# A change to a kernel

A Trainium2 kernel in Tile. Each change is traced through the code before it is run; then its result is given, and at the end why.

## The inputs

From the reference program:

~~~python
D_MODEL = 1024
BATCH = 1
SEQ = 1024
DEPTH = 1
D_MIX = 1024
POOL_WINDOWS = (2, 4, 8, 16)
POOL_WIDTH = 512
POOL_GROUP = POOL_WIDTH // len(POOL_WINDOWS)
N_HEADS = 8
N_KV_HEADS = 2
HEAD_DIM = 64
ATTN_WIDTH = N_HEADS * HEAD_DIM
KV_WIDTH = N_KV_HEADS * HEAD_DIM
N_IDX_HEADS = 8
IDX_DIM = 64
TOPK_MAX = 256
ROPE_THETA = 10000.0
Q_BLOCK = 128
EPS = 1e-6
SPLITS = (POOL_WIDTH, POOL_WIDTH, ATTN_WIDTH, KV_WIDTH, KV_WIDTH, ATTN_WIDTH,
          N_IDX_HEADS * IDX_DIM, IDX_DIM, N_IDX_HEADS)
D_IN_PROJ = 2888
DEPTH_2 = 2
N_MIXERS = 2
EXPAND = 2
D_INNER = EXPAND * D_MODEL
GLA_HEADS = 4
GLA_KEY_DIM = D_MODEL // 2
GLA_DK = GLA_KEY_DIM // GLA_HEADS
GLA_DV = D_INNER // GLA_HEADS
GLA_GATE_RANK = 16
GLA_GATE_TAU = 16.0
GLA_CHUNK = 64
GLA_IN = 2 * GLA_KEY_DIM + 2 * D_INNER + GLA_GATE_RANK
S5_GROUP = 16
S5_GROUPS = D_INNER // S5_GROUP
S5_STATE = 64
S5_DT_MIN = 1e-3
S5_DT_MAX = 1e-1
S5_IN = 2 * D_INNER
N_GLA = (DEPTH_2 + 1) // 2
N_S5 = DEPTH_2 // 2
def setup_inputs(seed=0):
    out = dict(first_inputs(seed))
    for name, value in second_inputs(seed + 1).items():
        if name != "x":
            out[name + "_2"] = value
    return out
def setup_inputs(seed=0):
    import zlib
    import numpy as np
    out = dict(_drawn_inputs(seed))
    spreads = {}
    factors = {'b_ada': 4.151,
     'q_norm_w': 8.0,
     'k_norm_w': 8.0,
     'gla_norm_2': 5.698,
     'gla_head_gain_2': 36.222,
     's5_norm_2': 47.412,
     's5_lam_re_2': 64.0,
     's5_lam_im_2': 23.845,
     's5_log_dt_2': 26.487,
     's5_b_re_2': 42.552,
     's5_b_im_2': 42.296,
     's5_c_re_2': 42.152,
     's5_c_im_2': 42.688,
     's5_b_glu_2': 60.053,
     'final_norm_2': 31.843}
    for name, (base, spread) in spreads.items():
        noise = np.random.default_rng([zlib.crc32(name.encode()), seed]).standard_normal(out[name].shape)
        drawn = base * np.exp(spread * noise) if base else spread * noise
        out[name] = __import__('jax').numpy.asarray(drawn.astype(out[name].dtype))
    for name, factor in factors.items():
        out[name] = (out[name] * factor).astype(out[name].dtype)
    return out
~~~

## The kernel

This version passes the check below. Parts that the changes do not touch are left out, as marked.

~~~python
from collections import deque
from contextlib import ExitStack
import numpy as np
import concourse.bass as bass
import concourse.tile as tile
from concourse import mybir
from concourse.masks import make_identity
F = mybir.dt.float32
R = mybir.dt.float32r
I32 = mybir.dt.int32
I16 = mybir.dt.int16
U16 = mybir.dt.uint16
BF = mybir.dt.bfloat16
AF = mybir.ActivationFunctionType
OP = mybir.AluOpType
# ... lines 16 to 18 left out
S = 1024
D = 1024
P = 128
NST = S // P
# ... lines 23 to 27 left out
def f32(ap):
    return ap.bitcast(F)
def row_bcast(ap, n, parts=P):
    return bass.AP(tensor=ap.tensor, offset=ap.offset, ap=[[0, parts], [1, n]])
class WStream:
    RING = 6
# ... lines 34 to 39 left out
        self.tiles = {}
# ... lines 41 to 45 left out
        self.gate = {}
        self.lo_of = {}
        self.hi_eng = ["act"]
        self.lo_eng = ["pool"]
    def put(self, kk, n, src, gate=None, lo=None):
        i = len(self.pieces)
        self.pieces.append((kk, n, src))
        if lo is not None:
            self.lo_of[i] = lo
        if gate is not None:
            self.gate[i] = gate
        return i
    def add(self, parts, kk, n):
        step = max(1, 1024 // n)
        ids = []
# ... lines 61 to 80 left out
    def pump(self, n=1):
        for _ in range(n):
            self.ahead()
            i = self.n_split
            if i >= self.n_dma or not (i in self.extra or i < self.released + self.RING):
                return
            kk, w, src = self.pieces[i]
            pool = self.extra.get(i, self.pool)
            hi = pool.tile([P, kk, w], R, name="whi")
            lo = pool.tile([P, kk, w], R, name="wlo")
            self.tiles[i] = (hi, lo)
            raw = self.raws.pop(i)
            self.n_split += 1
            if isinstance(src, tuple):
                for t, ap in zip((hi, lo), src):
                    self.g.nc.sync.dma_start(f32(t), ap)
                continue
            self.g.copy(self.hi_eng[i % len(self.hi_eng)], hi, raw)
            self.g.sub(self.lo_of.get(i, self.lo_eng[i % len(self.lo_eng)]), lo, raw, f32(hi))
        self.ahead()
    def take(self, ids):
        while self.n_split <= ids[-1]:
            n = self.n_split
            self.pump(1)
            assert self.n_split > n, "the ring is full"
        return [self.tiles[i] for i in ids]
# ... lines 107 to 109 left out
class G:
    def __init__(self, tc, A, ctx):
# ... lines 112 to 114 left out
        self.cst = ctx.enter_context(tc.tile_pool(name="cst", bufs=1))
        self.ps = ctx.enter_context(tc.tile_pool(name="ps", bufs=4, space=PSUM))
        self.psb = ctx.enter_context(tc.tile_pool(name="psb", bufs=2, space=PSUM))
        self.dram = ctx.enter_context(tc.tile_pool(name="dram", bufs=1, space=DRAM))
        self.ws = WStream(self, ctx)
    def bank(self):
        return self.ps.tile([P, 512], F, name="mm")
    def big(self):
        return self.psb.tile([P, 1024], F, name="big")
    def copy(self, eng, out, in_):
        nc = self.nc
        if eng == "act":
            nc.scalar.copy(out, in_)
        elif eng == "dve":
            nc.vector.tensor_copy(out, in_)
        else:
            nc.gpsimd.tensor_copy(out, in_)
    def tt(self, eng, out, a, b, op):
        e = self.nc.vector if eng == "dve" else self.nc.gpsimd
        e.tensor_tensor(out, a, b, op)
    def sub(self, eng, out, a, b):
        self.tt(eng, out, a, b, OP.subtract)
    def mm3(self, out, lhs, rhs, start, stop):
        nc = self.nc
        nc.tensor.matmul(out, lhsT=lhs[0], rhs=rhs[0], start=start, stop=False)
        nc.tensor.matmul(out, lhsT=lhs[0], rhs=rhs[1], start=False, stop=False)
        nc.tensor.matmul(out, lhsT=lhs[1], rhs=rhs[0], start=False, stop=stop)
    def rsqrt(self, pool, out, ssq, n, scale):
        nc = self.nc
        v = pool.tile([P, n], F, name=f"rs_v{n}", bufs=2 if n == 1 else 1)
        h = pool.tile([P, n], F, name=f"rs_h{n}", bufs=2 if n == 1 else 1)
        t = pool.tile([P, n], F, name=f"rs_t{n}", bufs=2 if n == 1 else 1)
        if n <= 4:
            nc.gpsimd.tensor_scalar(v, ssq, scale, EPS, op0=OP.mult, op1=OP.add)
            nc.gpsimd.tensor_tensor(h, v, self.mhalf[:, :n], OP.pow)
            nc.vector.tensor_tensor(t, h, h, OP.mult)
            nc.vector.tensor_tensor(t, t, v, OP.mult)
            nc.vector.scalar_tensor_tensor(t, t, -3.0, h, op0=OP.add, op1=OP.mult)
            nc.vector.tensor_scalar(out, t, -0.5, None, op0=OP.mult)
            return
        nc.vector.tensor_scalar(v, ssq, scale, EPS, op0=OP.mult, op1=OP.add)
        nc.vector.tensor_scalar(h.bitcast(I32), v.bitcast(I32), 1, None, op0=OP.logical_shift_right)
        nc.vector.tensor_scalar(out.bitcast(I32), h.bitcast(I32), -1.0, float(0x5F3759DF - 0x80000000),
                                op0=OP.mult, op1=OP.add)
        nc.vector.tensor_scalar(h, v, 0.5, None, op0=OP.mult)
        for _ in range(3):
            nc.vector.tensor_tensor(t, out, out, OP.mult)
            nc.vector.tensor_tensor(t, t, h, OP.mult)
            nc.vector.scalar_tensor_tensor(out, t, -1.5, out, op0=OP.add, op1=OP.mult)
# ... lines 164 to 168 left out
def load_vectors(g):
# ... lines 170 to 179 left out
    g.ident = g.cst.tile([P, P], F, name="ident")
# ... lines 181 to 185 left out
    ps = g.bank()
# ... lines 187 to 196 left out
    for half in range(2):
# ... lines 198 to 208 left out
def gemm_nat(g, hT, st, W, n, ps, rel=None):
# ... lines 210 to 219 left out
def gemm_tr(g, hT, half, W, c0, m, ps, rel=None):
# ... lines 221 to 236 left out
def block1(g, ctx_out):
    nc, tc, A, ws = g.nc, g.tc, g.A, g.ws
# ... lines 239 to 242 left out
    def pool(stack, name, bufs=1, side="left"):
        return stack.enter_context(tc.tile_pool(name=name, bufs=bufs, side=side, reuse_waits="tile"))
# ... lines 245 to 258 left out
    hpool = pool(hp, "b1h", side="right")
# ... lines 260 to 263 left out
    with ExitStack() as ph:
# ... lines 265 to 267 left out
        def load_x(i):
            nc.sync.dma_start(xn[:, 2 * i:2 * i + 2, :],
                              x[i * 256:(i + 1) * 256, :].rearrange("(t p) d -> p t d", p=P))
# ... lines 271 to 277 left out
        acc = sp.tile([P, 2 * D], F, name="acc")
# ... lines 279 to 285 left out
        def norm_x(half):
            sl = slice(half * 4, half * 4 + 4)
            for i in range(half * 4, half * 4 + 4):
                jk = sp.tile([P, D], BF, name="jk")
# ... lines 290 to 312 left out
        for half in range(2):
# ... lines 314 to 333 left out
    per = pool(bp, "b1per")
# ... lines 335 to 362 left out
    def norm_scale(pl, src, nh, dst, name):
        sq = pl.tile([P, nh, 64], F, name=name, bufs=1)
        nc.scalar.activation(sq, src, AF.Square)
        ss = pl.tile([P, nh], F, name=f"hss{nh}")
        nc.vector.tensor_reduce(ss, sq, axis=AX.X, op=OP.add)
# ... lines 368 to 382 left out
    W = ws.take(pk)
    for st in range(NST):
        ps = g.bank()
# ... lines 386 to 401 left out
    def key_index():
# ... lines 403 to 407 left out
        for half in range(2):
            hs = slice(half * 4, half * 4 + 4)
# ... lines 410 to 419 left out
    def keys():
        k3 = [kv[:, :, h * 64:h * 64 + 64] for h in range(2)]
        ss = sp.tile([P, 2, NST], F, name="kss", bufs=1)
# ... lines 423 to 453 left out
    def evac_qi(st, ps):
        t2 = sp.tile([P, 8, 64], F, name="qt2", bufs=1)
# ... lines 456 to 462 left out
    def tr_q(hl, dst, engs):
        ps = g.big()
        for i in range(8):
            nc.tensor.transpose(ps[:, i * P:(i + 1) * P].bitcast(R), hl[:, i].rearrange("p a b -> p (a b)"), g.identr)
        pv = ps.rearrange("p (h s) -> p h s", h=8)
# ... lines 468 to 488 left out
    W = ws.take(pqi)
# ... lines 490 to 494 left out
    for n in range(len(order) + 2):
        gs = gemm_steps(W, order[n], 512, ps := g.bank()) if n < len(order) else iter(())
# ... lines 497 to 509 left out
        for _ in gs:
# ... lines 511 to 516 left out
    for _ in kg:
# ... lines 518 to 524 left out
    def topk():
        th = tp.tile([P, 6], F, name="tkth")
        cnt = tp.tile([P, 6], F, name="tkc")
        above = tp.tile([P, 6], F, name="tka")
        inc = tp.tile([P, 6], F, name="tki")
        top = tp.tile([P, 6], F, name="tkh")
        jk = tp.tile([P, S], BF, name="tkg")
# ... lines 532 to 590 left out
        for _ in range(n):
# ... lines 592 to 609 left out
        nc.scalar.activation(m, a, AF.Copy, scale=1.0 / w)
# ... lines 611 to 615 left out
        for half in range(2):
# ... lines 617 to 623 left out
    for gi in (3, 2, 1, 0):
        W = ws.take(pug[gi])
# ... lines 626 to 645 left out
    def evac_q(st, ps):
        src = qpl.tile([P, 8, 64], F, name="qsrc")
        pv = ps.rearrange("p (h j) -> p h j", h=8)
# ... lines 649 to 652 left out
        t2 = qpl.tile([P, 8, 64], F, name="qt2")
# ... lines 654 to 663 left out
    W = ws.take(pq)
    ws.lo_eng = ["dve"]
    pend = deque()
    for st in range(NST):
        ps = g.bank()
# ... lines 669 to 674 left out
    W = ws.take(pga)
    ws.lo_eng = ["pool"]
    for st in range(NST):
        ps = g.bank()
# ... lines 679 to 686 left out
    for _ in tk_gen:
# ... lines 688 to 693 left out
    with ExitStack() as ph:
# ... lines 695 to 704 left out
        for c in range(4):
            cs = slice(c * 256, c * 256 + 256)
# ... lines 707 to 769 left out
        def values(i):
# ... lines 771 to 773 left out
            hs = slice(hp_ * 2, hp_ * 2 + 2)
# ... lines 775 to 789 left out
            def pv(j, pt):
# ... lines 791 to 823 left out
        def out_block(b):
# ... lines 825 to 844 left out
            rst = ap.tile([P, 1], F, name="rst")
# ... lines 846 to 849 left out
        def run(gens):
            gens = [ge for ge in gens if ge is not None]
# ... lines 852 to 868 left out
def pool_of(g, stack, name, bufs=1, side="left"):
    return stack.enter_context(g.tc.tile_pool(name=name, bufs=bufs, side=side, reuse_waits="tile"))
# ... lines 871 to 883 left out
def exp_exact(g, pl, out, x, w):
# ... lines 885 to 896 left out
    for i in range(1, 8):
        f *= i
        coefs.append(1.0 / f)
    horner(nc, out, r, coefs[::-1])
    nc.vector.tensor_scalar(m, n, -126.0, 127.0, op0=OP.max, op1=OP.min)
    nc.vector.tensor_tensor(n, n, m, OP.subtract)
# ... lines 903 to 906 left out
def sincos_exact(g, pl, sn, cs, x, w):
# ... lines 908 to 933 left out
    for out, one, other, step in ((sn, a, b, 0.0), (cs, b, a, 1.0)):
# ... lines 935 to 942 left out
def s5_tables(g):
    g.w_mat = g.dram.tile([P, P, P], F, name="w_mat")
    g.v_mat = g.dram.tile([2, P, P, P], F, name="v_mat")
    g.kp_d = g.dram.tile([P, 16, 240], F, name="kp_d")
    g.scan_d = g.dram.tile([2, P, P], F, name="scan_d")
def s5_prep(g, side):
    nc, A = g.nc, g.A
    NG, GQ, GN = 128, 32, 4
    whole = ExitStack()
    pl = pool_of(g, whole, "prep", side=side)
    part = ExitStack()
    pa = pool_of(g, part, "prepa", side=side)
# ... lines 955 to 980 left out
    cs = pa.tile([P, 64], F, name="cs")
    sincos_exact(g, pa, sn, cs, bb, 64)
# ... lines 983 to 987 left out
    nc.vector.tensor_tensor(Lr[:, 1, :], er, cs, OP.mult)
    nc.vector.tensor_tensor(Li[:, 1, :], er, sn, OP.mult)
    t1 = pa.tile([P, 4, 64], F, name="lt1")
    for m in (1, 2, 4):
# ... lines 992 to 996 left out
        nc.vector.tensor_tensor(t1[:, :m], ai, bi, OP.mult)
        nc.vector.tensor_tensor(outr, outr, t1[:, :m], OP.subtract)
        nc.vector.tensor_tensor(outi, ar, bi, OP.mult)
        nc.vector.tensor_tensor(t1[:, :m], ai, br, OP.mult)
        nc.vector.tensor_tensor(outi, outi, t1[:, :m], OP.add)
# ... lines 1002 to 1005 left out
    t2 = pa.tile([P, 64], F, name="lt2")
    nr = pa.tile([P, 64], F, name="nr")
    nc.vector.tensor_tensor(den, lre, lre, OP.mult)
    nc.vector.tensor_tensor(t2, lim, lim, OP.mult)
    nc.vector.tensor_tensor(den, den, t2, OP.add)
# ... lines 1011 to 1014 left out
    nc.vector.tensor_tensor(t2, Li[:, 1, :], lim, OP.mult)
    nc.vector.tensor_tensor(co[:, 0], co[:, 0], t2, OP.add)
# ... lines 1017 to 1019 left out
    nc.vector.tensor_tensor(t2, nr, lim, OP.mult)
    nc.vector.tensor_tensor(co[:, 3], co[:, 3], t2, OP.subtract)
# ... lines 1022 to 1025 left out
    ps = g.bank()
    for i in range(2):
        nc.tensor.transpose(ps[:, i * P:(i + 1) * P], co[:, 2 * i:2 * i + 2, :].rearrange("p a b -> p (a b)"), g.ident)
    nc.tensor.transpose(ps[0:16, 256:384], dnat, g.ident)
    nc.vector.tensor_copy(ctb, ps[:, 0:256].rearrange("p (a g) -> p a g", a=2))
    nc.vector.tensor_copy(dT, ps[0:16, 256:384])
    for k in range(9):
        ps = g.bank()
        for i, b0 in enumerate((1, 4, 0, 2)):
            nc.tensor.transpose(ps[:, i * P:(i + 1) * P], nat[:, k, b0:b0 + 2, :].rearrange("p a b -> p (a b)"), g.ident)
        nc.scalar.copy(tab[:, :, k, :], ps.rearrange("p (i g) -> p i g", i=4))
        yield
    nc.sync.dma_start(g.scan_d[0], tab[:, 2, 8, :])
    sM = pa.tile([P, P], F, name="sM")
    nc.gpsimd.tensor_scalar(sM, tab[:, 3, 8, :], -1.0, 1.0, op0=OP.mult, op1=OP.mult)
    nc.sync.dma_start(g.scan_d[1], sM)
    part.close()
    pb = pool_of(g, whole, "prepb", side=side)
    def load(q):
        qs = slice(q * GQ, q * GQ + GQ)
        Bst = pb.tile([P, GQ, 16], F, name="Bst")
        Bsw = pb.tile([P, GQ, 16], F, name="Bsw")
# ... lines 1048 to 1051 left out
        for j, nm in enumerate(("s5_c_re_2", "s5_c_im_2")):
            c = pb.tile([P, 4, P], F, name=f"Cn{j}")
# ... lines 1054 to 1056 left out
            Cn.append(c)
        return Bst, Bsw, Cn
    nxt = load(0)
    yield
    for q in range(NG // GQ):
        qs = slice(q * GQ, q * GQ + GQ)
        Bst, Bsw, Cn = nxt
        B1 = pb.tile([P, GQ, 16], F, name="B1")
        B2 = pb.tile([P, GQ, 16], F, name="B2")
# ... lines 1066 to 1071 left out
        for j in range(2):
            ps = g.bank()
            for a in range(4):
                nc.tensor.transpose(ps[:, a * P:(a + 1) * P], Cn[j][:, a, :], g.ident)
            C = pb.tile([P, GQ, 16], F, name=f"C{j}")
            nc.scalar.copy(C.rearrange("p g o -> p (g o)"), ps)
            CC.append(C)
# ... lines 1079 to 1081 left out
        nc.gpsimd.tensor_tensor(B2, B2, Bsw, OP.subtract)
        dd = pb.tile([16, GQ, 16], F, name="dd")
        nc.gpsimd.tensor_tensor(dd, g.ident[0:16, 0:16][:, None, :].to_broadcast([16, GQ, 16]),
                                dT[:, qs, None].to_broadcast([16, GQ, 16]), OP.mult)
        yield
        def first(g0):
            gs = slice(g0, g0 + GN)
            gg = slice(q * GQ + g0, q * GQ + g0 + GN)
            vc = pb.tile([P, GN, 9, 16], F, name="vc", bufs=2)
            vt = pb.tile([P, GN, 9, 16], F, name="vt")
            for out, C, ty in ((vc, CC[0], 0), (vt, CC[1], 1)):
                nc.vector.tensor_tensor(out, C[:, gs, None, :].to_broadcast([P, GN, 9, 16]),
# ... lines 1094 to 1096 left out
            wsb = pb.tile([P, GN, 8, 16], F, name="wsb", bufs=2)
            wt = pb.tile([P, GN, 8, 16], F, name="wt")
            for out, Bm, ty in ((wsb, B1, 2), (wt, B2, 3)):
                tk = tab[:, ty, 0:8, gg][:, ::-1, :]
                nc.gpsimd.tensor_tensor(out, Bm[:, gs, None, :].to_broadcast([P, GN, 8, 16]),
# ... lines 1102 to 1107 left out
        for g0 in range(0, GQ, GN):
            gs = slice(g0, g0 + GN)
            gg = slice(q * GQ + g0, q * GQ + g0 + GN)
            vc, wsb = made
            if g0 + GN < GQ:
                made = first(g0 + GN)
                yield
            vh = pb.tile([P, GN, 8, 16], R, name="vh")
            vl = pb.tile([P, GN, 8, 16], R, name="vl")
            nc.scalar.copy(vh, vc[:, :, 1:9, :])
            nc.gpsimd.tensor_tensor(vl, vc[:, :, 1:9, :], f32(vh), OP.subtract)
            for i, v in enumerate((vh, vl)):
                nc.sync.dma_start(g.v_mat[i, :, gg, :], f32(v).rearrange("p g k o -> p g (k o)"))
            kt = pb.tile([16, GN, P], F, name="ktl")
            ps = g.bank()
            for i in range(GN):
                nc.tensor.matmul(ps[0:16, i * P:(i + 1) * P], lhsT=B1[:, g0 + i, :],
                                 rhs=vc[:, i, 0:8, :].rearrange("p k o -> p (k o)"), start=True, stop=True)
            nc.scalar.copy(kt, ps[0:16].rearrange("p (a b) -> p a b", a=GN))
            nc.vector.tensor_tensor(kt[:, :, 0:16], kt[:, :, 0:16], dd[:, gs, :], OP.add)
            nc.sync.dma_start(g.kp_d[gg, :, 112:240].rearrange("g i x -> i g x"), kt)
            ps = g.bank()
            for i in range(GN):
                nc.tensor.transpose(ps[:, i * P:(i + 1) * P], wsb[:, i].rearrange("p t i -> p (t i)"), g.ident)
            wo = pb.tile([P, GN, P], F, name="wo")
            nc.scalar.copy(wo, ps.rearrange("p (a b) -> p a b", a=GN))
            nc.sync.dma_start(g.w_mat[:, gg, :], wo)
            if g0 == GN and q + 1 < NG // GQ:
                nxt = load(q + 1)
            yield
    whole.close()
    g.prep_steps = None
def gla(g, xn2, xstack, prep):
    nc, tc, A, ws = g.nc, g.tc, g.A, g.ws
# ... lines 1142 to 1147 left out
    pv = [ws.add([wcols(1024 + i * 512, 512)], 8, 512) for i in range(4)]
# ... lines 1149 to 1153 left out
    z_d = g.dram.tile([4, S, 512], F, name="gz_d")
    hp = ExitStack()
    hpool = pool_of(g, hp, "glh")
    hT = (hpool.tile([P, 8, S], R, name="h_hi"), hpool.tile([P, 8, S], R, name="h_lo"))
    build_hT(g, xn2, hT, g.col("gla_norm_2"))
    xstack.close()
    pp = ExitStack()
    zpp = pool_of(g, pp, "glz", bufs=2)
    dp = ExitStack()
    spp = pool_of(g, dp, "glw", bufs=2)
    prep_gen = prep("right")
    def step(n=1):
        for _ in range(n):
            next(prep_gen, None)
# ... lines 1168 to 1172 left out
    W = ws.take(pr)
    for half in range(2):
        ps = g.bank()
        gemm_tr(g, hT, half, W, 0, 16, ps[0:16], pr if half else None)
        nc.scalar.copy(rT[:, half * 512:half * 512 + 512], ps[0:16])
        ws.pump(1)
    rmask = spp.tile([P, S], BF, name="rmask", bufs=1)
    nc.gpsimd.memset(rmask, 1.0)
    nc.gpsimd.memset(rmask.rearrange("p (c t) -> p c t", t=64)[:, :, 0:1], 0.0)
    def decay(h):
        la = spp.tile([P, S], F, name="la", bufs=1)
        for half in range(2):
            sl = slice(half * 512, half * 512 + 512)
            ps = g.bank()
# ... lines 1187 to 1193 left out
            nc.vector.tensor_tensor(la[:, sl], la[:, sl], e, OP.subtract)
        nc.vector.tensor_tensor_scan(la, rmask, la, 0.0, OP.mult, OP.add)
        nc.sync.dma_start(b_d[h], la)
    for i in range(2):
        W = ws.take(pqk[i])
        for h in range(4):
            for half in range(2):
                ps = g.bank()
                gemm_tr(g, hT, half, W, h * P, P, ps, pqk[i] if h == 3 and half else None)
                st_ = zpp.tile([P, 512], F, name="stg", bufs=3)
                g.copy("act" if half else "dve", st_, ps)
                nc.sync.dma_start(q_d[i, h, :, half * 512:half * 512 + 512], st_)
                ws.pump(1)
# ... lines 1207 to 1209 left out
    dp.close()
    cp = ExitStack()
    core_pools = []
    def open_core():
        for _ in prep_gen:
            pass
        core_pools.append(pool_of(g, cp, "gll", bufs=2, side="right"))
        t = load(0, 0)
        yield
        yield from prep_unit(0, 0, t)
    core_gen = iter(())
    def load(h, half):
        t = {}
        sl = slice(half * 512, half * 512 + 512)
# ... lines 1224 to 1227 left out
    def load_vz(h, st):
        sl = slice(st * P, (st + 1) * P)
# ... lines 1230 to 1232 left out
        nc.sync.dma_start(z, z_d[h, sl, :])
        return v, z
    def split_v(v, eng):
        hi = wk2.tile([P, 512], R, name="vh")
        lo = wk2.tile([P, 512], R, name="vl")
        nc.scalar.copy(hi, v)
        g.sub(eng, lo, v, f32(hi))
        return hi, lo
    def prep_unit(h, half, t):
# ... lines 1242 to 1257 left out
        nc.gpsimd.tensor_tensor(c8(ek), c8(bc)[:, :, 63:64].to_broadcast([P, 8, 64]), c8(bc), OP.subtract)
# ... lines 1259 to 1263 left out
        def split(nm, src, eng, bufs=2):
            hi = core_pools[0].tile([P, 512], R, name=nm + "h", bufs=bufs)
            lo = core_pools[0].tile([P, 512], R, name=nm + "l", bufs=bufs)
            nc.scalar.copy(hi, src)
# ... lines 1268 to 1282 left out
        ps = g.bank()
        for p in range(4):
            nc.tensor.transpose(ps[:, p * P:(p + 1) * P], ek[:, p * P:(p + 1) * P], g.ident)
        ke = (core_pools[0].tile([P, 512], R, name="keh"), core_pools[0].tile([P, 512], R, name="kel"))
        nc.scalar.copy(ke[0], ps)
        nc.vector.tensor_tensor(ke[1], ps, f32(ke[0]), OP.subtract)
        u["ke"] = ke
        yield
        ps = g.bank()
        for p in range(4):
            for e, lh in ((0, "kg"), (1, "kk")):
                o = slice(p * P + e * 64, p * P + e * 64 + 64)
                g.mm3(ps[:, o], [a[:, p * P:(p + 1) * P] for a in u[lh]], [a[:, o] for a in u["qg"]], True, True)
        am = core_pools[0].tile([P, 512], F, name="am", bufs=1)
        nc.scalar.copy(am, ps)
# ... lines 1298 to 1304 left out
    def core(h, st, v, z):
        u = res[h, st // 4]
        p = st % 4
        sl = slice(p * P, (p + 1) * P)
        pb = g.big()
        pk, po = pb[:, 0:512], pb[:, 512:1024]
        if st < NST - 1:
            g.mm3(pk, [a[:, sl] for a in u["ke"]], v, True, True)
        g.mm3(po, [a[:, sl] for a in u["am"]], v, True, st == 0)
        yield
        if st > 0:
            g.mm3(po, [a[:, sl] for a in u["qp"]], st8["S"][1:], False, True)
        if st < NST - 1:
# ... lines 1318 to 1324 left out
            nc.scalar.copy(Shi, Sf)
# ... lines 1326 to 1328 left out
        rst = wk2.tile([P, 1], F, name="rst")
        y = wk2.tile([P, 512], F, name="y")
        nc.scalar.activation(y, po, AF.Square, accum_out=ssq)
        g.rsqrt(wk2, rst, ssq, 1, 1.0 / 512)
        nc.vector.scalar_tensor_tensor(y, po, rst, z, op0=OP.mult, op1=OP.mult)
        yield
        ps = g.bank()
        for j in range(4):
            nc.tensor.transpose(ps[:, j * P:(j + 1) * P], y[:, j * P:(j + 1) * P], g.ident)
        yh = wk2.tile([P, 4, P], R, name="yh")
        yl = wk2.tile([P, 4, P], R, name="yl")
        pv_ = ps.rearrange("p (a b) -> p a b", a=4)
        nc.scalar.copy(yh, pv_)
        nc.vector.tensor_tensor(yl, pv_, f32(yh), OP.subtract)
        yield
        if st == 0:
            if h > 0:
                ws.release(pwo[h - 1])
            st8["W"] = ws.take(pwo[h])
        for nh in range(2):
            cs = slice(nh * 512, nh * 512 + 512)
            ps = g.bank()
            for j in range(4):
                g.mm3(ps, (yh[:, j], yl[:, j]), [a[:, 0, cs] for a in st8["W"][j]], j == 0, j == 3)
            nc.vector.tensor_tensor(xacc[:, st, cs], xacc[:, st, cs], ps, OP.add)
        if h == 3:
            nc.sync.dma_start(g.x3_d[st * P:(st + 1) * P, :], xacc[:, st, :])
            ssq = wk2.tile([P, 1], F, name="ssq")
            rst = wk2.tile([P, 1], F, name="rst")
            jk = wk2.tile([P, D], BF, name="y")
            nc.scalar.activation(jk, xacc[:, st, :], AF.Square, accum_out=ssq)
            g.rsqrt(wk2, rst, ssq, 1, 1.0 / D)
            nc.vector.tensor_scalar(xacc[:, st, :], xacc[:, st, :], rst, None, op0=OP.mult)
    for kind, pw, dst in ((0, pv, v_d), (1, pz, z_d)):
        for h in range(4):
            W = ws.take(pw[h])
            if kind == 1 and h == 3:
                core_gen = open_core()
            for st in range(NST):
                ps = g.bank()
                gemm_nat(g, hT, st, W, 512, ps, pw[h] if st == NST - 1 else None)
                st_ = zpp.tile([P, 512], F, name="stg", bufs=3)
                if kind == 0:
                    g.copy("act" if st % 2 else "dve", st_, ps)
                else:
                    nc.scalar.activation(st_, ps, AF.Silu)
                    g.tt("dve", st_, st_, gain, OP.mult)
                nc.sync.dma_start(dst[h, st * P:(st + 1) * P, :], st_)
                ws.pump(1)
                step(1 if (h * NST + st) % 4 else 2)
                next(core_gen, None)
    for _ in core_gen:
        pass
    pp.close()
    hp.close()
    outs = ExitStack()
    xacc = pool_of(g, outs, "xacc").tile([P, NST, D], F, name="xacc")
    nc.sync.dma_start(xacc, g.x2_d.rearrange("(t p) d -> p t d", p=P))
    wp = ExitStack()
    wk2 = pool_of(g, wp, "glk", bufs=2)
# ... lines 1389 to 1394 left out
    nxt = load(*units[1])
    gens = deque()
    def turn():
        first = list(gens)
        if len(first) == 4:
            first.append(first.pop(0))
        for ge in first:
            if next(ge, 0) == 0:
                gens.remove(ge)
    pg = iter(())
    for n, (h, st) in enumerate(items):
        if st % 4 == 0:
            for _ in pg:
                pass
            ui = n // 4 + 1
            pg = prep_unit(*units[ui], nxt) if ui < len(units) else iter(())
            nxt = load(*units[ui + 1]) if ui + 1 < len(units) else None
        gens.append(core(h, st, vs.pop(n), vz.pop(n)[1]))
        if n + 1 < len(items):
            vs[n + 1] = split_v(vz[n + 1][0], "pool" if n % 2 else "dve")
        turn()
        next(pg, None)
        if n + 2 < len(items):
            vz[n + 2] = load_vz(*items[n + 2])
        next(pg, None)
        ws.pump(1)
    while gens:
        turn()
    ws.release(pwo[3])
    wp.close()
    cp.close()
    return xacc, outs
def s5(g, xn3, xstack, out):
    nc, A, ws = g.nc, g.A, g.ws
    w_in = A["s5_w_in_2"][0]
    w_glu = A["s5_w_glu_2"][0]
    w_out = A["s5_w_out_2"][0]
    NO = 16
    LAG = 2
    u_d = g.dram.tile([8, 16, P, P], F, name="su_d")
    z_d = g.dram.tile([NO, P, S], F, name="sz_d")
# ... lines 1436 to 1442 stand in the diff
    hpool = pool_of(g, hp, "s5h", side="right")
    hT = (hpool.tile([P, 8, S], R, name="h_hi"), hpool.tile([P, 8, S], R, name="h_lo"))
    build_hT(g, xn3, hT, g.col("s5_norm_2"), perm=True)
    xstack.close()
    xp = ExitStack()
    X = pool_of(g, xp, "s5x").tile([P, P, P], F, name="X")
    nc.gpsimd.memset(X[:, 0], 0.0)
    def octet(o):
        return slice(o * 8, o * 8 + 8)
    def put_u(o):
        return ws.put(8, P, [((slice(None),) * 3, u_d.rearrange("t i g c -> (t i) g c")[:, octet(o), :])],
                      gate=lambda: spilled[o])
    def put_T(o):
        kp = g.kp_d
        src = []
        for t in range(8):
            src.append(((slice(t * 16, t * 16 + 16), slice(None), slice(None)),
                        bass.AP(tensor=kp.tensor, offset=kp.offset + o * 8 * 3840 + (7 - t) * 16,
                                ap=[[240, 16], [3840, 8], [1, P]])))
# ... lines 1462 to 1467 stand in the diff
    for i in range(NO + LAG):
        first.append(("u" if i < NO else "z", i % NO, put_cols(w_in, 8, i * P)))
# ... lines 1470 to 1486 stand in the diff
        stage = stg.tile([P, S], F, name="w4")
        project(W, stage, ids)
        for j in range(8):
            nc.sync.dma_start(u_d[:, :, o * 8 + j, :].rearrange("t i c -> i t c"),
                              stage[j * 16:j * 16 + 16, :].rearrange("p (t c) -> p t c", t=8))
        spilled[o] = True
# ... lines 1493 to 1499 stand in the diff
        ps = g.big()
        for j in range(8):
            g.mm3(ps[:, j * P:(j + 1) * P], [a[:, j, :] for a in W], [a[:, j, :] for a in U], True, True)
        nc.vector.tensor_copy(X[:, 1:P, octet(o)], ps.rearrange("p (g n) -> p n g", g=8)[:, 0:P - 1, :])
        ps = g.big()
        for j in range(8):
            g.mm3(ps[:, j * P:(j + 1) * P], [a[:, j, :] for a in U], [a[:, j, :] for a in T], True, True)
        ws.release(ids)
        yp = stg.tile([P, 8, 8, 16], F, name="w4")
# ... lines 1509 to 1539 stand in the diff
    y_hi = ypool.tile([P, NO, 512], R, name="y_hi")
    y_lo = ypool.tile([P, NO, 512], R, name="y_lo")
# ... lines 1542 to 1581 stand in the diff
    def load_y(pair):
        sl = slice(pair * 2, pair * 2 + 2)
        t = stg.tile([P, 2, 512], F, name="w4")
        nc.sync.dma_start(t, y_d[sl].rearrange("e p c -> p e c"))
        g.copy("act" if pair % 2 else "dve", y_hi[:, sl], t)
        g.sub("pool" if pair % 2 else "dve", y_lo[:, sl], t, f32(y_hi[:, sl]))
    qp = ExitStack()
    qpool = pool_of(g, qp, "s5q")
    q_hi = qpool.tile([P, NO, 512], R, name="q_hi")
    q_lo = qpool.tile([P, NO, 512], R, name="q_lo")
    fn = qpool.tile([P, D], F, name="fn")
# ... lines 1593 to 1611 stand in the diff
                if k == 8:
                    ws.release(pglu[half][e][:1])
                    ws.pump(1)
# ... lines 1615 to 1634 stand in the diff
                for nh in range(2):
# ... lines 1636 to 1660 stand in the diff
        g = G(tc, A, ctx)
        g.x2_d = g.dram.tile([S, D], F, name="x2_d")
        g.x3_d = g.dram.tile([S, D], F, name="x3_d")
        with tc.manual_schedule():
            load_vectors(g)
            s5_tables(g)
            xs = ExitStack()
            xn2 = block1(g, xs)
            xacc, outs = gla(g, xn2, xs, lambda side: s5_prep(g, side))
            s5(g, xacc, outs, A["out"])
_INS = [
    "x", "c", "norm_w", "w_ada", "b_ada", "w_in", "q_norm_w", "k_norm_w", "w_pool", "pool_scale", "w_out",
    "gla_norm_2", "gla_w_in_2", "gla_w_gate_up_2", "gla_b_gate_2", "gla_head_gain_2", "gla_w_out_2", "s5_norm_2",
    "s5_w_in_2", "s5_lam_re_2", "s5_lam_im_2", "s5_log_dt_2", "s5_b_re_2", "s5_b_im_2", "s5_c_re_2", "s5_c_im_2",
    "s5_d_2", "s5_w_glu_2", "s5_b_glu_2", "s5_w_out_2", "final_norm_2",
]
def _shape_tables():
    half = 32
    freqs = (10000.0 ** (-np.arange(half, dtype=np.float32) / half)).astype(np.float32)
    ang = np.arange(S, dtype=np.float32)[:, None] * freqs[None]
    c = np.cos(ang).astype(np.float32)
    s = np.sin(ang).astype(np.float32)
    t = np.arange(1, 17, dtype=np.float32)
    inv = np.stack([1.0 / np.minimum(t, w) for w in (2, 4, 8, 16)]).astype(np.float32)
    return {"rope_cos": np.concatenate([c, c], 1), "rope_sin": np.concatenate([-s, s], 1), "inv_count": inv}
def kernel(**inputs):
    import concourse.bacc as _bacc
    from concourse.bass_utils import run_bass_kernel_spmd as _run
    nc = _bacc.Bacc("TRN2", target_bir_lowering=False, num_devices=1)
    arrays, A = {}, {}
    given = {name: inputs[name] for name in _INS}
    given.update(_shape_tables())
    for name, value in given.items():
        a = np.ascontiguousarray(value)
        arrays[f"in_{name}_dram"] = a
        A[name] = nc.dram_tensor(f"in_{name}_dram", a.shape, mybir.dt.from_np(a.dtype), kind="ExternalInput").ap()
    A["out"] = nc.dram_tensor("out_0_dram", (1, S, D), F, kind="ExternalOutput").ap()
    with tile.TileContext(nc) as tc:
        model_kernel(tc, A)
    r = _run(nc, [arrays], core_ids=[0])
    return r.results[0]["out_0_dram"]
~~~

## The check

Each version is built for the chip and then run in the instruction-level simulator with its race detector on. The run must end, and the outputs must be finite and agree with the reference within bounds. A version can fail by a data race, a semaphore race, a deadlock, NaN or inf, wrong values, a read of memory that it has not written, or a refusal by the build. The simulator fills memory that was never written with NaN and refuses most reads of bytes that still belong to an earlier tile. Tile gives a tile its slot at its first write; tiles of one tag take their slots in the order in which the code first writes them, while other ready work may be reordered; a deadlock over slots is found when the kernel is built.

## Change 1, to the kernel above

~~~diff
--- before.py
+++ after.py
@@ -1436,7 +1436,7 @@
     yp_d = g.dram.tile([NO, P, S], F, name="syp_d")
     y_d = g.dram.tile([NO, P, 512], F, name="sy_d")
     spilled = [False] * NO
-    scanned = [False]
+    scanned = [False, False]
     sp = ExitStack()
     stg = pool_of(g, sp, "s5s", bufs=3, side="right")
     hp = ExitStack()
@@ -1462,6 +1462,8 @@
         return ws.put(8, P, src)
     def put_m(m, o):
         return ws.put(8, P, [((slice(None),) * 3, m[:, octet(o), :])])
+    def put_V(o):
+        return ws.put(8, P, (g.v_mat[0, :, octet(o), :], g.v_mat[1, :, octet(o), :]))
     def put_cols(w, nk, c0):
         return [ws.put(8, P, [((slice(None),) * 3, g.kview(w, k0 * P, 8, c0, P))]) for k0 in range(0, nk, 8)]
     first = []
@@ -1470,17 +1472,19 @@
         if i >= LAG:
             first.append(("x", i - LAG, [put_u(i - LAG), put_m(g.w_mat, i - LAG), put_T(i - LAG)]))
     second = [(i, put_cols(w_in, 8, 2048 + i * P)) for i in range(LAG, NO)]
-    third = [[ws.put(8, P, X[:, :, octet(o)].rearrange("p n g -> p g n"), gate=lambda: scanned[0]),
-              ws.put(8, P, (g.v_mat[0, :, octet(o), :], g.v_mat[1, :, octet(o), :]))] for o in range(NO)]
+    NA = 5
+    third = [[put_V(o),
+              ws.put(8, P, X[:, :, octet(o)].rearrange("p n g -> p g n"), gate=lambda o=o: scanned[o >= NA])]
+             for o in range(NO)]
     pglu, pout = [], []
     for half in range(2):
         pglu.append([put_cols(w_glu, 16, e * P) for e in range(NO)])
         pout.append([ws.put(1, S, [((slice(None),) * 3, g.kview(w_out, k * P, 1, 0, S))]) for k in range(16)])
-    def project(W, stage, ids):
+    def project(W, stage, ids, silu=False):
         for half in range(2):
             ps = g.bank()
             gemm_tr(g, hT, half, W, 0, P, ps, ids if half else None)
-            g.copy("act", stage[:, half * 512:half * 512 + 512], ps)
+            nc.scalar.activation(stage[:, half * 512:half * 512 + 512], ps, AF.Silu if silu else AF.Copy)
             ws.pump(1)
     def do_u(o, ids):
         W = ws.take(ids)
@@ -1493,7 +1497,7 @@
     def do_z(i, ids):
         W = ws.take(ids)
         stage = stg.tile([P, S], F, name="w4")
-        project(W, stage, ids)
+        project(W, stage, ids, True)
         nc.sync.dma_start(z_d[i], stage)
     def do_x(o, ids):
         U, W, T = ws.take(ids)
@@ -1509,31 +1513,42 @@
         nc.scalar.copy(yp.rearrange("c t g o -> c g t o"), ps.rearrange("c (g t o) -> c g t o", g=8, t=8))
         nc.sync.dma_start(yp_d[o], yp.rearrange("c t g o -> c (t g o)"))
         ws.pump(2)
-    def scan():
-        t1 = hpool.tile([P, P], F, name="sc1")
-        t2 = hpool.tile([P, P], F, name="sc2")
-        LM = hpool.tile([P, 2, P], F, name="scLM")
-        nc.sync.dma_start(LM, g.scan_d.rearrange("a p g -> p a g"))
+    LM = hpool.tile([P, 2, P], F, name="scLM")
+    nc.sync.dma_start(LM, g.scan_d.rearrange("a p g -> p a g"))
+    def scan(g0, g1):
+        gs = slice(g0, g1)
+        t1 = hpool.tile([P, g1 - g0], F, name="sc1")
+        t2 = hpool.tile([P, g1 - g0], F, name="sc2")
         for n in range(2, P):
-            nc.vector.tensor_tensor(t2[0:64], X[64:128, n - 1], LM[64:128, 1], OP.mult)
-            nc.vector.tensor_tensor(t2[64:128], X[0:64, n - 1], LM[0:64, 1], OP.mult)
-            nc.vector.tensor_tensor(t1, X[:, n - 1], LM[:, 0], OP.mult)
-            nc.vector.tensor_tensor(t2, t2, X[:, n], OP.add)
-            nc.vector.tensor_tensor(X[:, n], t1, t2, OP.add)
+            nc.vector.tensor_tensor(t2[0:64], X[64:128, n - 1, gs], LM[64:128, 1, gs], OP.mult)
+            nc.vector.tensor_tensor(t2[64:128], X[0:64, n - 1, gs], LM[0:64, 1, gs], OP.mult)
+            nc.vector.tensor_tensor(t1, X[:, n - 1, gs], LM[:, 0, gs], OP.mult)
+            nc.vector.tensor_tensor(t2, t2, X[:, n, gs], OP.add)
+            nc.vector.tensor_tensor(X[:, n, gs], t1, t2, OP.add)
             yield
     ws.hi_eng, ws.lo_eng = ["act"], ["pool", "dve", "dve"]
+    sgen = scan(0, NA * 8)
     for kind, i, ids in first:
         {"u": do_u, "x": do_x, "z": do_z}[kind](i, ids)
-    sgen = scan()
-    per = -(-(P - 2) // len(second))
+        if kind == "x" and i >= NA:
+            for _ in range(-(-(P - 2) // (NO - NA))):
+                next(sgen, None)
+    for _ in sgen:
+        pass
+    scanned[0] = True
+    sgen = scan(NA * 8, P)
+    per = -(-(P - 2) // (len(second) - 1))
     ws.hi_eng, ws.lo_eng = ["act"], ["pool"]
+    early = []
     for i, ids in second:
+        if i == NO - 1:
+            for o in range(2):
+                early.append(stg.tile([P, 8, P], F, name="w4"))
+                nc.sync.dma_start(early[o], yp_d[o].rearrange("c (t x) -> c t x", t=8))
         do_z(i, ids)
         for _ in range(per):
             next(sgen, None)
-    for _ in sgen:
-        pass
-    scanned[0] = True
+    scanned[1] = True
     hp.close()
     yp = ExitStack()
     ypool = pool_of(g, yp, "s5y", side="right")
@@ -1542,40 +1557,48 @@
     wpool = pool_of(g, xp, "s5w", bufs=2)
     ypend = deque()
     def load_yp(o):
-        t = stg.tile([P, 8, P], F, name="w4")
-        nc.sync.dma_start(t, yp_d[o].rearrange("c (t x) -> c t x", t=8))
-        return t
+        for t, y in enumerate((y_hi, y_lo)):
+            nc.sync.dma_start(f32(y[:, o]), yp_d[o, :, t * 512:t * 512 + 512])
     def y_out():
         o, ya = ypend.popleft()
-        for half in range(2):
+        pb = g.big()
+        for t in range(8):
+            nc.tensor.transpose(pb[:, t * P:(t + 1) * P], ya[:, t], g.ident)
+        nc.scalar.copy(y_hi[:, o], pb[:, 0:512])
+        nc.vector.tensor_tensor(y_lo[:, o], pb[:, 0:512], f32(y_hi[:, o]), OP.subtract)
+        stage = wpool.tile([P, 512], F, name="w2")
+        nc.vector.tensor_copy(stage, pb[:, 512:1024])
+        nc.sync.dma_start(y_d[o], stage)
+    AHEAD = 3
+    ws.hi_eng, ws.lo_eng = ["act"], ["pool"]
+    for o in range(2, AHEAD):
+        load_yp(o)
+    ws.pump(ws.RING)
+    for o in range(NO):
+        V, X_ = ws.take(third[o])
+        ya = early[o] if o < 2 else stg.tile([P, 8, P], F, name="w4")
+        for a in range(2):
             ps = g.bank()
-            for t in range(4):
-                nc.tensor.transpose(ps[:, t * P:(t + 1) * P], ya[:, half * 4 + t], g.ident)
-            if half == 0:
-                nc.scalar.copy(y_hi[:, o], ps)
-                nc.vector.tensor_tensor(y_lo[:, o], ps, f32(y_hi[:, o]), OP.subtract)
-            else:
-                stage = wpool.tile([P, 512], F, name="w2")
-                nc.vector.tensor_copy(stage, ps)
-                nc.sync.dma_start(y_d[o], stage)
-    ws.hi_eng, ws.lo_eng = ["act"], ["pool"]
-    nxt = load_yp(0)
-    for o in range(NO):
-        X_, V = ws.take(third[o])
-        ps = g.big()
-        for j in range(8):
-            g.mm3(ps[:, j * P:(j + 1) * P], [a[:, j, :] for a in X_], [a[:, j, :] for a in V], True, True)
+            for j in range(4):
+                g.mm3(ps[:, j * P:(j + 1) * P], [b[:, a * 4 + j, :] for b in X_], [b[:, a * 4 + j, :] for b in V],
+                      True, True)
+            yh = ya[:, :, a * 64:a * 64 + 64]
+            y4 = yh.rearrange("c t (g o) -> c t g o", g=4)
+            pv = ps.rearrange("c (g t o) -> c t g o", g=4, t=8)
+            for b, y in enumerate((y_hi, y_lo)):
+                ts = slice(b * 4, b * 4 + 4)
+                part = y4[:, ts]
+                if o >= 2:
+                    part = f32(y[:, o]).rearrange("c (t g o) -> c t g o", t=4, g=8)[:, :, a * 4:a * 4 + 4]
+                nc.vector.tensor_tensor(y4[:, ts], part, pv[:, ts], OP.add)
+            nc.scalar.activation(yh, yh, AF.Gelu_apprx_tanh)
         ws.release(third[o])
-        ya = nxt
-        if o + 1 < NO:
-            nxt = load_yp(o + 1)
-        y4 = ya.rearrange("c t (g o) -> c t g o", g=8)
-        nc.vector.tensor_tensor(y4, y4, ps.rearrange("c (g t o) -> c t g o", g=8, t=8), OP.add)
-        nc.scalar.activation(ya, ya, AF.Gelu_apprx_tanh)
         if ypend:
             y_out()
         ypend.append((o, ya))
-        ws.pump(2)
+        ws.pump(3)
+        if o + AHEAD < NO:
+            load_yp(o + AHEAD)
     y_out()
     xp.close()
     ws.hi_eng, ws.lo_eng = ["act"], ["pool", "dve"]
@@ -1593,19 +1616,53 @@
     nc.sync.dma_start(fn, row_bcast(A["final_norm_2"], D))
     x3v = g.x3_d.rearrange("(c t) d -> t c d", t=8)
     outv = out[0].rearrange("(c t) d -> t c d", t=8)
+    def load_z(half, e):
+        t = stg.tile([P, 2, 512], F, name="w4")
+        nc.sync.dma_start(t[:, 1], z_d[e, :, half * 512:half * 512 + 512])
+        return t
+    def gate(e, t):
+        nc.vector.tensor_tensor(t[:, 0], f32(y_hi[:, e]), f32(y_lo[:, e]), OP.add)
+        g.tt("dve" if e % 2 else "pool", t[:, 0], t[:, 0], t[:, 1], OP.mult)
+    def finish(row, a, jk):
+        ss = qpool.tile([P, 1], F, name="fss", bufs=2)
+        rst = qpool.tile([P, 1], F, name="frs", bufs=2)
+        nc.scalar.activation(jk, a, AF.Square, accum_out=ss)
+        yield
+        g.rsqrt(qpool, rst, ss, 1, 1.0 / D)
+        nc.vector.scalar_tensor_tensor(a, a, rst, fn, op0=OP.mult, op1=OP.mult)
+        nc.sync.dma_start(outv[row], a)
+    def accumulators():
+        acc = []
+        for tq in range(4):
+            if tq < 2:
+                a = g.big()
+                acc.append([a[:, 0:512], a[:, 512:]])
+            else:
+                acc.append([g.bank(), g.bank()])
+        return acc
+    def load_x(row):
+        x4 = stg.tile([P, D], F, name="w4")
+        nc.sync.dma_start(x4, x3v[row])
+        return x4
+    def add_x(x4, a):
+        for nh in range(2):
+            cs = slice(nh * 512, nh * 512 + 512)
+            nc.vector.tensor_tensor(x4[:, cs], x4[:, cs], a[nh], OP.add)
+    def late(tiles, acc):
+        for tq in (2, 3, 0, 1):
+            if tq < 2:
+                tiles[tq] = load_x(tq)
+                yield
+                add_x(tiles[tq], acc[tq])
+            yield from finish(tq, tiles[tq], g.bank().bitcast(BF))
+            yield
+    fp = ExitStack()
+    rest = iter(())
+    zs = deque([load_z(0, 0)])
     for half in range(2):
         hs = slice(half * 512, half * 512 + 512)
-        def gate(e):
-            t = stg.tile([P, 2, 512], F, name="w4")
-            nc.sync.dma_start(t[:, 1], z_d[e, :, hs])
-            nc.vector.tensor_tensor(t[:, 0], f32(y_hi[:, e]), f32(y_lo[:, e]), OP.add)
-            g.tt("pool", t[:, 0], t[:, 0], t[:, 1], OP.mult)
-            nc.scalar.activation(t[:, 1], t[:, 1], AF.Sigmoid)
-            g.tt("dve", t[:, 0], t[:, 0], t[:, 1], OP.mult)
-            return t
-        nxt = gate(0)
+        gate(0, zs[0])
         for e in range(NO):
-            t = nxt
             W = ws.take(pglu[half][e][:1])
             ps = g.bank()
             for k in range(16):
@@ -1615,20 +1672,21 @@
                     W = ws.take(pglu[half][e][1:])
                 g.mm3(ps, [a[:, k % 8, :] for a in W[0]], (y_hi[:, k], y_lo[:, k]), k == 0, k == 15)
             ws.release(pglu[half][e][1:])
+            ws.pump(2)
+            t = zs.popleft()
             if e + 1 < NO:
-                nxt = gate(e + 1)
+                zs.append(load_z(half, e + 1))
+                gate(e + 1, zs[0])
             nc.scalar.activation(t[:, 1], ps, AF.Sigmoid, bias=g.col("s5_b_glu_2")[:, e:e + 1])
             g.tt("dve", t[:, 0], t[:, 0], t[:, 1], OP.mult)
             nc.scalar.copy(q_hi[:, e], t[:, 0])
             g.sub("dve", q_lo[:, e], t[:, 0], f32(q_hi[:, e]))
-            ws.pump(1)
-        acc = []
-        for tq in range(4):
-            if tq < 2:
-                a = g.big()
-                acc.append([a[:, 0:512], a[:, 512:]])
-            else:
-                acc.append([g.bank(), g.bank()])
+            next(rest, None)
+        acc = accumulators()
+        if half == 1:
+            yp.close()
+            x4 = pool_of(g, fp, "s5f", side="right").tile([P, 5, D], F, name="x4")
+            nc.sync.dma_start(x4[:, 0:4], x3v[4:8].rearrange("t c d -> c t d"))
         for k in range(16):
             W = ws.take(pout[half][k:k + 1])[0]
             for tq in range(4):
@@ -1636,25 +1694,30 @@
                     g.mm3(acc[tq][nh], [a[:, k, tq * P:(tq + 1) * P] for a in (q_hi, q_lo)],
                           [a[:, 0, nh * 512:nh * 512 + 512] for a in W], k == 0, k == 15)
             ws.release(pout[half][k:k + 1])
-            ws.pump(1)
+            ws.pump(2)
             if half == 0 and k < 8:
                 load_y(k)
-        for tq in range(4):
-            x4 = stg.tile([P, D], F, name="w4")
-            nc.sync.dma_start(x4, x3v[half * 4 + tq])
-            ss = qpool.tile([P, 2], F, name="fss")
-            for nh in range(2):
-                cs = slice(nh * 512, nh * 512 + 512)
-                nc.vector.tensor_tensor(x4[:, cs], x4[:, cs], acc[tq][nh], OP.add)
-                nc.scalar.activation(acc[tq][nh], x4[:, cs], AF.Square, accum_out=ss[:, nh:nh + 1])
-            s1 = qpool.tile([P, 1], F, name="fs1")
-            rst = qpool.tile([P, 1], F, name="frs")
-            nc.vector.tensor_tensor(s1, ss[:, 0:1], ss[:, 1:2], OP.add)
-            g.rsqrt(qpool, rst, s1, 1, 1.0 / D)
-            nc.vector.scalar_tensor_tensor(x4, x4, rst, fn, op0=OP.mult, op1=OP.mult)
-            nc.sync.dma_start(outv[half * 4 + tq], x4)
+            if half == 0 and k == 12:
+                tiles = {tq: load_x(tq) for tq in (2, 3)}
+        if half == 0:
+            zs.append(load_z(1, 0))
+            for tq in (2, 3):
+                add_x(tiles[tq], acc[tq])
+            rest = late(tiles, acc)
+            next(rest)
+        else:
+            gens = []
+            for tq in range(4):
+                for nh in range(2):
+                    cs = slice(nh * 512, nh * 512 + 512)
+                    nc.vector.tensor_tensor(x4[:, tq, cs], x4[:, tq, cs], acc[tq][nh], OP.add)
+                gens.append(finish(4 + tq, x4[:, tq], x4[:, 4]))
+                next(gens[-1])
+                if tq:
+                    next(gens[tq - 1], None)
+            next(gens[-1], None)
+    fp.close()
     qp.close()
-    yp.close()
     sp.close()
 def model_kernel(tc, A):
     with ExitStack() as ctx:
~~~

### Trace

1. The hunks in order.
- `scanned` becomes two flags. `put_V` is added. `third` lists V before X, with gate `scanned[o >= NA]` and NA = 5.
- `project` gains `silu`. `do_z` stores silu(z) to `z_d`.
- `scan(g0, g1)` runs on group slices; LM is loaded earlier in `hpool`. The first scan is spread over `do_x`, the second over `second`.
- `early`: two `stg` tiles of tag `w4` (bufs 3), loaded from `yp_d` before `do_z(15)`.
- `load_yp` now writes into `y_hi`/`y_lo`. `y_out` uses one `g.big()`. The output loop goes by halves of four groups.
- Tail: `load_z`, `gate`, `finish`, `late`, `load_x`, `zs`, pool `s5f` on the right, `yp.close()` moved up, scratch `g.bank().bitcast(BF)`.

2. First scan. Does it read X before `do_x` writes it? `do_x(o)` writes `X[:, 1:P, octet(o)]`; scan(0, 40) touches groups 0 to 39, that is o = 0..4. It starts after `do_x(5)`, when all five are written. Steps: ceil(126/11) = 12 per trip, 11 trips, 132 ≥ 126. Later `do_x` writes touch groups 40 and up. Column 0 is the memset. Closed.

3. Second scan. `second` has 14 items; per = ceil(126/13) = 10, so it ends inside trip 13, before `scanned[1] = True`. X pieces with o < 5 may be split meanwhile, reading groups below 40 while the scan writes 40 to 127: disjoint. `X[64:128]` and `LM[64:128]` both start in quadrant 2, so the two-input hang condition in the Trainium skill's VectorE page is not met. sc1 at widths 40 and 88 shares one slot sized to 88. Closed.

4. Ring. Each `put_V` has a tuple source, as `pump` handles with `isinstance(src, tuple)`. `take` asks V then X, indices ascending. During the last `second` trip at most six pieces beyond the released count are split: V0 to X2 at the furthest, whose gate is open. The body of `ahead` is left out; the gate is called without arguments and `o=o` permits that.

5. `early`. At i = 15: early[0], early[1], then the z15 stage make three `w4` tiles. At o = 2 the new `ya` follows the `y_out` of o = 0 (issued in trip 1), and z15 frees after its DMA. At o = 3, `y_out` of 1 has been issued. At o = 15 two `ya` are live. Closed at three slots.

6. Layout. `yp_d[o]` rows are (t g o), 1024 values; `y_hi[:, o]` receives t = 0..3 and `y_lo` t = 4..7. `part` is viewed t=4, g=8 and sliced to groups a*4..a*4+3. `pv` is (g=4, t=8, o=16) = 512, one bank. `y4[:, ts]` matches as [128, 4, 4, 16]. One PSUM input per `tensor_tensor`. `y_out(o)` overwrites `y_hi[:, o]` only after those adds; load_yp(2) precedes trip 2, and trip o loads o + 3. The values agree with the old form.

7. Gating algebra. Before: y·z·sigmoid(z). Now `z_d` holds silu(z) and `gate` multiplies by it. Same product. `gate` writes `t[:, 0]` and reads `t[:, 1]` from the DMA. Closed.

8. PSUM in the tail. acc[2] and acc[3] take the four `mm` banks; `add_x` for 2 and 3 reads them before half 1 takes a bank. acc[0] and acc[1] hold both `big` slots until `late` adds them at trips 4 and 7 of half 1, and the next `g.big()` follows trip 15. `late` yields ten times against 17 calls, so it finishes.

9. Is `activation(jk, ...)` with jk = `g.bank().bitcast(BF)` legal? It is a bf16 ScalarE write into PSUM at a static address. The Trainium skill's PSUM page says such a write must have a 4-byte dtype and that the back end's verifier checks it. The contents are never read, so values do not suffer. Whether this build runs that verifier does not show; a real risk of refusal stays open.

10. `w4` slots around the half boundary. Half 0, trip e: z(e) and z(e+1), two live. In the out loop `load_y(k)` for k < 8 comes and goes. At k = 12, `tiles = {tq: load_x(tq) for tq in (2, 3)}`: two live. Then `zs.append(load_z(1, 0))`: three live, all slots. `next(rest)` runs `finish(2)` only up to its first `yield`; tile 2 still owes `scalar_tensor_tensor` and its output DMA.

11. Half 1, e = 0: `gate(0, zs[0])`, the matmuls, `t = zs.popleft()`, then `zs.append(load_z(half, e + 1))`. Its DMA is the first write of a fourth `w4` tile. Which of the three has had its last access by then? Tile 2: its `finish` resumes at `next(rest, None)` at the end of this trip. Tile 3: resumes at trips 1 and 2. z(1,0): its sigmoid, multiply, copy and subtract stand below the load. None.

12. Can later work pass the wait? After the load comes `gate(1, zs[0])`, whose VectorE add writes the new tile. z(1,0) is freed only by `g.tt("dve", ...)` and `g.sub("dve", q_lo...)`, later on the same VectorE queue; tile 2 is freed after a VectorE `scalar_tensor_tensor`, later still. The VectorE queue is strict FIFO by the Trainium skill's PSUM page. In written order, the add waits for the slot and the slot waits for work behind the add: a cycle. If ready work is moved ahead at build, the sigmoid chain of z(1,0) depends on nothing in the fourth tile and could free its slot first. The kernel runs inside `tc.manual_schedule()`, which points to written order.

13. Rest of the tail. At e = 1: z1, z2 and tile 3, three live. At e = 3, `load_x(0)` comes with tile 3 already out: three. `yp.close()` follows the last `y_hi` read, and `s5f` (20 KiB) replaces 64 KiB. `fss` and `frs` have two slots with two `finish` live. No further fault.

14. Weighing. Scan, ring, layout and algebra hold. Two places stay: the bf16 scratch in PSUM, and four live `w4` tiles on three slots at the first trip of half 1. The second is a cycle in the written order on every run; only reordering at build would open it. The forecast is a slot deadlock found at build, with a pass possible if the schedule may move the sigmoid chain up.

Verdict before the run: it deadlocks (chance of passing: 40 in 100).

### Result

The version deadlocked.

~~~text
DeadlockException: Deadlock detected!
Tile w4_20911 (needed by I-20913, InstTensorTensor from kernel.py::1624) is waiting for a slot of tag 'w4' (without tag= or offset=, a tile's tag is its name) of pool 's5s' (bufs=3); all of that tag's slots are held by w4_20744, w4_20746, w4_20838.
If the tiles on a line above must be live at the same time, raise bufs= for their tag or give some of them another tag.
  line 1761, in kernel: with tile.TileContext(nc) as tc:
~~~

## Trying a fix

Steps 10 to 12 found it. w4_20911 is z(1,1), needed by the add of `gate` (I-20913, line 1624). The three holders in `s5s` (bufs=3) are tiles 2 and 3 and z(1,0). Advancing `rest` before `load_z` finishes tile 2 first.

~~~diff
--- before.py
+++ after.py
@@ -1674,4 +1674,5 @@
             ws.release(pglu[half][e][1:])
             ws.pump(2)
+            next(rest, None)
             t = zs.popleft()
             if e + 1 < NO:
@@ -1682,5 +1683,4 @@
             nc.scalar.copy(q_hi[:, e], t[:, 0])
             g.sub("dve", q_lo[:, e], t[:, 0], f32(q_hi[:, e]))
-            next(rest, None)
         acc = accumulators()
         if half == 1:
~~~

At trip 0 of half 1, tile 2 gets its last scaling and output DMA before z(1,1) is written, leaving tile 3 and two z tiles. Tile 3 ends at trip 2; `load_x(0)` at trip 3 and `load_x(1)` at trip 6 each join two z tiles: three again. A trip holds `ps` and one scratch bank of four. The risk left is a fault that the deadlock hid, chiefly the bf16 write into PSUM, which a build check may refuse. Chance of passing: 77 in 100.

The patched version was refused by the build.

~~~text
DOES NOT COMPILE: (Activation: I-20847)Source Kernel "kernel:"File "kernel.py",line 1629 [INTERNAL_ERROR] [NCC_IBIR311] Only Matmult and Memset instructions can write BF16 outputs to PSUM
[cut]
~~~

### A second try, on top of the first

The slot deadlock is gone; the fault it hid, left open in step 9, now shows. NCC_IBIR311 names Activation I-20847 at line 1629, the Square in `finish`. The message is cut after its backtrace starts, but the refusal is whole. `late` passes `g.bank().bitcast(BF)` as `jk`: one 2 KiB bank is 512 fp32 or 1024 bf16 values, and the view was narrowed so that all D = 1024 squares fit. A repair can use fp32 scratch in that bank. `g.big()` would fit a whole row, but acc[0] and acc[1] hold both its slots when the first `finish` starts. Squaring two halves of 512 columns into the same bank, with two partial sums, needs no new space, as the earlier tail did. The other printed bf16 scratch tiles lie in SBUF pools.

~~~diff
--- before.py
+++ after.py
@@ -1625,9 +1625,11 @@
         g.tt("dve" if e % 2 else "pool", t[:, 0], t[:, 0], t[:, 1], OP.mult)
     def finish(row, a, jk):
-        ss = qpool.tile([P, 1], F, name="fss", bufs=2)
+        ss = qpool.tile([P, 2], F, name="fss", bufs=2)
         rst = qpool.tile([P, 1], F, name="frs", bufs=2)
-        nc.scalar.activation(jk, a, AF.Square, accum_out=ss)
+        for nh in range(2):
+            nc.scalar.activation(jk[:, 0:512], a[:, nh * 512:nh * 512 + 512], AF.Square, accum_out=ss[:, nh:nh + 1])
         yield
-        g.rsqrt(qpool, rst, ss, 1, 1.0 / D)
+        nc.vector.tensor_tensor(ss[:, 0:1], ss[:, 0:1], ss[:, 1:2], OP.add)
+        g.rsqrt(qpool, rst, ss[:, 0:1], 1, 1.0 / D)
         nc.vector.scalar_tensor_tensor(a, a, rst, fn, op0=OP.mult, op1=OP.mult)
         nc.sync.dma_start(outv[row], a)
@@ -1655,5 +1657,5 @@
                 yield
                 add_x(tiles[tq], acc[tq])
-            yield from finish(tq, tiles[tq], g.bank().bitcast(BF))
+            yield from finish(tq, tiles[tq], g.bank())
             yield
     fp = ExitStack()
~~~

Every Square of the tail now writes fp32: 512 columns of one PSUM bank in `late`, and 512 columns of `x4[:, 4]` in half 1. The two partial sums add up to the row's sum before `rsqrt`. Bank counts and the order of `w4` tiles do not change; the `fss` tile grows by 4 bytes. What remains is a race or value fault that the two refusals hid. Chance of passing: 84 in 100.

The patched version passed the check.

The run confirms that both refusals are gone and that the values stay within bounds; the patched version was not run on a chip. The patch cures both faults. It gives up one whole-row Square for two, and tile 2's scaling now goes ahead of the next `gate`. "as the earlier tail did" holds for the two partial sums, not for "the same bank": the earlier tail squared into `acc[tq][nh]`, one bank per half.

## Why change 1 failed

The slot rule of the check decides the deadlock: tiles of one tag are first written in written order, and the work that frees a slot must not be held behind the operation that waits for it. Before the change, each `x4` had its scaling and output DMA written before the next half's `gate(0)`, so no row tile crossed the boundary.

The second fault was of dtype. By the Trainium skill's PSUM page, ScalarE writes to PSUM must have a 4-byte dtype, and the compiler back end applies this at a static address. That no one reads the values does not exempt the write. Before the change, the squares went to fp32 accumulator halves that had already been read.

On a chip. The build stops while the instructions are being ordered, so no program exists and nothing reaches a chip.

The trace in hindsight. Steps 10 to 12 decided the first result. The result settles the doubt of step 12: ready work was not moved ahead to free a slot. Step 11 is right that tile 3 "resumes at trips 1 and 2": `late` was advanced once before half 1, trip 0 finishes tile 2, trip 1 starts tile 3's squares and trip 2 scales it. Step 9 left the bf16 write open; the first patched version got past the slots and the build refused that write, so step 9 had named a second real fault. The patched version writes fp32 there. Step 4 rested on left-out `ahead`.

To carry over. When a change makes tiles of one tag outlive a loop boundary, count those live at the first trip of the next loop, and check that the work that frees one of them is not held behind the request that exceeds `bufs`. Check the dtype of scratch writes to PSUM too, even where nothing reads them.
